# A change to a kernel

A Trainium2 kernel in Tile. Each change is traced through the code before it is run; then its result is given, and at the end why.

## The inputs

From the reference program:

~~~python
D_MODEL = 1024
BATCH = 1
SEQ = 1024
DEPTH = 2
CTX_LEN = 256
GRID_W = 64
HEAD_DIM = 64
D_MIX = D_MODEL
D_LRU = D_MIX // 2
LRU_BLOCKS = D_LRU // HEAD_DIM
LRU_BLOCK = D_LRU // LRU_BLOCKS
LRU_CONV_W = 4
LRU_PAD = (2, 1)
LRU_C = 8.0
GA_HEADS = D_MIX // 4 // HEAD_DIM
GA_KV = GA_HEADS // 2
WA_HEADS = D_MIX // 4 // HEAD_DIM
WA_KV = WA_HEADS // 2
WINDOW = 128
Q_BLOCK = 128
D_FF = 2816
FFN_CONV_W = 3
FFN_PAD = (1, 1)
ROPE_BASE = 10000.0
EPS = 1e-6
NEG_INF = -1e30
ATTN_SCALE = HEAD_DIM ** -0.5
IN_SPLITS = (D_LRU, D_LRU, GA_HEADS * HEAD_DIM, GA_KV * HEAD_DIM, GA_KV * HEAD_DIM,
             WA_HEADS * HEAD_DIM, WA_KV * HEAD_DIM, WA_KV * HEAD_DIM)
D_IN = sum(IN_SPLITS)
kernel_name = "hymba_style_rglru_gqa_swa_convffn_dit"
_drawn_inputs = setup_inputs
def setup_inputs(seed: int = 0) -> dict:
    key = jax.random.key(seed)
    ks = jax.random.split(key, 26)
    f32 = jnp.float32
    def nrm(k, shape, s):
        return jax.random.normal(k, shape, f32) * s
    u = jax.random.uniform(ks[12], (DEPTH, 2, D_LRU), f32, 0.9, 0.999)
    a0 = u ** (1.0 / LRU_C)
    lam = jnp.log(a0) - jnp.log1p(-a0)
    return {
        "x": nrm(ks[0], (BATCH, SEQ, D_MODEL), 1.0),
        "c": nrm(ks[1], (BATCH, D_MODEL), 1.0),
        "ctx": nrm(ks[2], (BATCH, CTX_LEN, D_MODEL), 1.0),
        "c_ctx": nrm(ks[3], (D_MODEL,), 1.0),
        "w_mod": nrm(ks[4], (DEPTH, D_MODEL, 6 * D_MODEL), 0.5 * D_MODEL ** -0.5),
        "b_mod": nrm(ks[5], (DEPTH, 6 * D_MODEL), 0.02),
        "norm1_g": 1.0 + nrm(ks[6], (DEPTH, D_MODEL), 0.05),
        "w_in": nrm(ks[7], (DEPTH, D_MODEL, D_IN), D_MODEL ** -0.5),
        "lru_conv_w": nrm(ks[8], (DEPTH, LRU_CONV_W, D_LRU), LRU_CONV_W ** -0.5),
        "lru_conv_b": nrm(ks[9], (DEPTH, D_LRU), 0.01),
        "lru_w_a": nrm(ks[10], (DEPTH, 2, LRU_BLOCKS, LRU_BLOCK, LRU_BLOCK), LRU_BLOCK ** -0.5),
        "lru_b_a": nrm(ks[11], (DEPTH, 2, D_LRU), 0.01),
        "lru_w_x": nrm(ks[13], (DEPTH, 2, LRU_BLOCKS, LRU_BLOCK, LRU_BLOCK), LRU_BLOCK ** -0.5),
        "lru_b_x": nrm(ks[14], (DEPTH, 2, D_LRU), 0.01),
        "lru_lam": lam,
        "ga_q_norm_g": 1.0 + nrm(ks[15], (DEPTH, HEAD_DIM), 0.05),
        "ga_k_norm_g": 1.0 + nrm(ks[16], (DEPTH, HEAD_DIM), 0.05),
        "wa_sink": nrm(ks[17], (DEPTH, WA_HEADS), 0.5),
        "w_out": nrm(ks[18], (DEPTH, D_MIX, D_MODEL), D_MIX ** -0.5),
        "norm2_g": 1.0 + nrm(ks[19], (DEPTH, D_MODEL), 0.05),
        "w_up": nrm(ks[20], (DEPTH, D_MODEL, 2 * D_FF), D_MODEL ** -0.5),
        "ffn_conv_w": nrm(ks[21], (DEPTH, FFN_CONV_W, 2 * D_FF), FFN_CONV_W ** -0.5),
        "ffn_conv_b": nrm(ks[22], (DEPTH, 2 * D_FF), 0.01),
        "w_down": nrm(ks[23], (DEPTH, D_FF, D_MODEL), D_FF ** -0.5),
        "final_norm_g": 1.0 + nrm(ks[24], (D_MODEL,), 0.05),
    }
def setup_inputs(seed=0):
    import zlib
    import numpy as np
    out = dict(_drawn_inputs(seed))
    spreads = {}
    factors = {'lru_b_a': 45.345,
     'lru_b_x': 24.375,
     'ga_q_norm_g': 8.0,
     'ga_k_norm_g': 8.0,
     'wa_sink': 64.0,
     'norm2_g': 3.007,
     'ffn_conv_b': 8.0}
    for name, (base, spread) in spreads.items():
        noise = np.random.default_rng([zlib.crc32(name.encode()), seed]).standard_normal(out[name].shape)
        drawn = base * np.exp(spread * noise) if base else spread * noise
        out[name] = jnp.asarray(drawn.astype(out[name].dtype))
    for name, factor in factors.items():
        out[name] = (out[name] * factor).astype(out[name].dtype)
    return out
~~~

## The kernel

This version passes the check below. Parts that the changes do not touch are left out, as marked.

~~~python
import math
from contextlib import ExitStack
import numpy as np
import concourse.bass as bass
import concourse.tile as tile
from concourse import mybir
F32 = mybir.dt.float32
F32R = mybir.dt.float32r
BF16 = mybir.dt.bfloat16
AF = mybir.ActivationFunctionType
OP = mybir.AluOpType
AX = mybir.AxisListType
P = 128
D = 1024
KT = D // P
SEQ = 1024
CTX = 256
TOK = SEQ + CTX
DEPTH = 2
HD = 64
DFF = 2816
NH = DFF // P
EPS = 1e-6
CHUNKS = {"c": (0, CTX), "A": (CTX, 512), "B": (CTX + 512, 512), "B0": (CTX + 512, 256), "B1": (CTX + 768, 256)}
PAD = 1288
PC, PL = 2, 260
NROW = 116
O_N1, O_N2, O_CW, O_CB, O_BA, O_BX, O_LAM, O_BM, O_FG = 0, 8, 16, 32, 36, 44, 52, 60, 108
SB0 = 16640
SB_END = 229368
class Region:
    def __init__(self, b, base, size):
        self.b, self.base, self.size, self.at = b, base, size, 0
    def take(self, name, shape, dtype=F32):
        t = self.b.sb(name, shape, dtype, self.base + self.at)
        n = int(np.prod(shape[1:])) * (2 if dtype == BF16 else 4)
# ... lines 37 to 42 stand in the diff
        self.n = 0
        self.ps_i = {}
    def sb(self, name, shape, dtype, off):
        self.n += 1
        return self.nc.alloc_sbuf_tensor_at(f"{name}_{self.n}", list(shape), dtype, offset=off).ap()
    def bank(self, ring):
        i = self.ps_i.get(ring, 0)
        self.ps_i[ring] = i + 1
        return self.banks[ring[i % len(ring)]]
    def act(self, out, in_, func=AF.Copy, **kw):
        return self.nc.scalar.activation(out, in_, func, **kw)
    def mm(self, out, lhsT, rhs, start, stop):
        return self.nc.tensor.matmul(out, lhsT, rhs, start=start, stop=stop)
    def tr(self, out, in_, n=P):
        return self.nc.tensor.transpose(out, in_, self.ident[:n, :n])
    def stt(self, out, in0, scalar, in1, op0, op1, eng=None):
        return (eng or self.nc.vector).scalar_tensor_tensor(out, in0, scalar, in1, op0=op0, op1=op1)
    def split(self, hi, lo, src, pool_lo=False):
        self.act(hi, src)
        if pool_lo:
            self.nc.gpsimd.tensor_tensor(lo, src, hi.bitcast(F32), op=OP.subtract)
        else:
            self.nc.vector.tensor_sub(lo, src, hi.bitcast(F32))
    def gemm(self, out, terms):
        n = len(terms) * 3
        i = 0
        for (wh, wl), (xh, xl) in terms:
            for a, b in ((wh, xh), (wh, xl), (wl, xh)):
                self.mm(out, a, b, i == 0, i == n - 1)
                i += 1
    def layout(self):
        at = SB0
        def reg(size):
            nonlocal at
            r = Region(self, at, size)
            at += size
# ... lines 79 to 90 stand in the diff
        if off is None:
            off = self.W0 + (self.w_i % 6) * 4096
            self.w_i += 1
        return self.sb("w", [P, 1024], F32R, off)
    def rawslot(self):
        t = self.sb("raw", [P, 1024], F32, self.R0 + (self.r_i % 2) * 4096)
        self.r_i += 1
        return t
    def weight(self, src, kk, n, offs=(None, None), pool_lo=True):
        raw = self.rawslot()
        self.nc.sync.dma_start(raw.rearrange("p (k n) -> p k n", k=kk), src)
        hi, lo = self.wslot(offs[0]), self.wslot(offs[1])
        self.split(hi, lo, raw, pool_lo=pool_lo)
        return hi.rearrange("p (k n) -> p k n", k=kk), lo.rearrange("p (k n) -> p k n", k=kk)
    def xtile(self, k, ch):
        if ch == "c":
            t = self.sb("ac", [P, 2, CTX], F32R, self.A0 + (32 + k) * 2048)
            return t[:, 0], t[:, 1]
        i = (0 if ch == "A" else 16) + 2 * k
        return tuple(self.sb("a", [P, 512], F32R, self.A0 + (i + j) * 2048) for j in range(2))
    def xlo(self, k, ch):
        if ch == "c":
            return self.A0 + (32 + k) * 2048 + 1024
        return self.A0 + ((0 if ch == "A" else 16) + 2 * k + 1) * 2048
    def new_x(self, chunks):
        return {ch: [self.xtile(k, ch) for k in range(KT)] for ch in chunks}
    def constants(self):
        nc, io, rc = self.nc, self.io, self.rc
        cst = self.sb("cst", [P, 516 + 128], F32, self.X0)
        nc.sync.dma_start(cst, io["cst"])
        self.ident = rc.take("ident", [P, P])
        nc.vector.tensor_copy(self.ident, cst[:, 0:128])
        self.identb = rc.take("identb", [P, P], BF16)
        nc.vector.tensor_copy(self.identb, cst[:, 0:128])
        self.masks = rc.take("masks", [P, 4, P], BF16)
        nc.vector.tensor_copy(self.masks.rearrange("p a b -> p (a b)"), cst[:, 128:640])
        self.bm = rc.take("bm", [P, 4])
        nc.vector.tensor_copy(self.bm, cst[:, 640:644])
        self.ones = rc.take("ones", [P, 1])
        nc.vector.memset(self.ones, 1.0)
        self.ones32 = rc.take("ones32", [P, 32])
        nc.vector.memset(self.ones32, 1.0)
        self.epsc = rc.take("epsc", [P, 1])
        nc.vector.memset(self.epsc, EPS)
        self.rope_at = rc.base + rc.at
        rc.take("rope", [P, 8, 2, HD])
        self.pcol = [rc.take("pcol", [P, NROW]) for _ in range(DEPTH)]
        self.fcol = [rc.take("fcol", [P, 4, 44]) for _ in range(DEPTH)]
        self.mod = [rc.take("mod", [P, 6, 2, KT]) for _ in range(DEPTH)]
        self.gs = [rc.take("gs", [P, 2, 2, KT]) for _ in range(DEPTH)]
        self.cond = rc.take("cond", [P, KT, 32])
        self.lcol = rc.take("lcol", [P, DEPTH, 4, 8])
        self.qkg = [rc.take("qkg", [P, 2, HD]) for _ in range(DEPTH)]
        self.sink = [rc.take("sink", [P, 4]) for _ in range(DEPTH)]
        self.small = [rc.take("small", [P, 60]) for _ in range(4)]
        self.mt = [rc.take("mt", [P, 32]) for _ in range(3)]
    def load_x(self, ch):
        nc, io = self.nc, self.io
        c0, n = CHUNKS[ch]
# ... lines 150 to 165 left out
    def htiles(self):
        return [self.sb("h", [P, TOK], F32, self.H0 + k * 5120) for k in range(KT)]
# ... lines 168 to 171 left out
    def params_early(self):
        nc, io = self.nc, self.io
# ... lines 174 to 176 left out
        ps = self.bank((6,))
# ... lines 178 to 180 left out
    def params_load(self, l, o):
        nc, io = self.nc, self.io
        ra = self.sb("ra", [NROW, P], F32, o)
        rows = [(io["norm1_g"][l], O_N1, 8), (io["norm2_g"][l], O_N2, 8),
# ... lines 185 to 203 left out
        ps = self.bank((4,))
        self.tr(ps[:, :NROW], ra, NROW)
        self.act(self.pcol[l], ps[:, :NROW])
        ps = self.bank((5,))
# ... lines 208 to 235 left out
    def mod_step(self, l, step, raw=None):
        nc = self.nc
        j, k = divmod(step, KT)
        if raw is None:
            raw = self.rawslot()
# ... lines 241 to 251 left out
        ps = self.bank((6,))
# ... lines 253 to 264 left out
    def mod_rows(self, l, js, width, bufs):
        nc = self.nc
        pc = self.pcol[l]
        todo, raws = [], {}
        for j in js:
            cs = range(2 if j < 2 or l < DEPTH - 1 else 1)
            w = width // len(cs)
            todo += [(j, cs, w, c0, k) for c0 in range(0, D, w) for k in range(KT)]
        def load(i):
            if i >= len(todo):
                return
            j, cs, w, c0, k = todo[i]
            raws[i] = self.sb("mraw", [P, w], F32, bufs[i % len(bufs)])
            nc.sync.dma_start(raws[i], self.io["w_mod"][l][k * P:(k + 1) * P, j * D + c0:j * D + c0 + w])
        for i in range(len(bufs)):
            load(i)
        for i, (j, cs, w, c0, k) in enumerate(todo):
            yield
            raw = raws.pop(i)
            if k == 0:
                acc = [self.sb("macc", [P, w], F32, self.rope_at + 4 * w * c) for c in cs]
            for c in cs:
                col = self.cond[:, k, c:c + 1]
                if k == 0:
                    nc.vector.tensor_scalar(acc[c], raw, col, None, op0=OP.mult)
                else:
                    self.stt(acc[c], raw, col, acc[c], OP.mult, OP.add)
            load(i + len(bufs))
            if k < KT - 1:
                continue
            yield
            yield
            ng = w // P
            ps = self.bank((7,))
            for c in cs:
                for g in range(4):
                    o = (g % ng) * P
                    nc.tensor.matmul(ps[32 * g:32 * g + 32, c * P:(c + 1) * P], self.ones32,
                                     acc[c][:, o:o + P], start=True, stop=True, tile_position=(0, 32 * g))
            s = self.sb("ms", [P, 256], F32, self.rope_at)[:, :P * len(cs)]
            nc.vector.tensor_copy(s, ps[:, :P * len(cs)])
            yield
            ps = self.bank((7,))
            n0 = c0 // P
            for c in cs:
                self.tr(ps[:, c * P:(c + 1) * P], s[:, c * P:(c + 1) * P])
            for c in cs:
                v = ps[:, c * P:(c + 1) * P].rearrange("p (g r) -> p r g", g=4)[:, 0, :ng]
                m = self.mod[l][:, j, c, n0:n0 + ng]
                nc.vector.tensor_tensor(m, v, pc[:, O_BM + 8 * j + n0:O_BM + 8 * j + n0 + ng], op=OP.add)
                if j in (1, 4):
                    q = (O_N1 if j == 1 else O_N2) + n0
                    self.stt(self.gs[l][:, j // 4, c, n0:n0 + ng], m, 1.0, pc[:, q:q + ng], OP.add, OP.mult)
    def mod_fill(self):
        for s in (*range(16, 32), *range(40, 48)):
            self.mod_step(0, s, self.sb("mraw", [P, 1024], F32, self.X0 + 35872) if s < 32 else None)
            yield
    def rstd_from(self, out, v, t):
# ... lines 323 to 325 left out
        nc.vector.tensor_tensor(t, out, out, op=OP.mult)
        nc.vector.tensor_tensor(t, t, v, op=OP.mult)
        nc.vector.tensor_scalar(t, t, -0.5, 1.5, op0=OP.mult, op1=OP.add)
        nc.vector.tensor_tensor(out, out, t, op=OP.mult)
    def stats_add(self, ch, k):
        nc = self.nc
        c0, n = CHUNKS[ch]
        src = self.h[k][:, c0:c0 + n]
        if k < 2:
            acc = self.sb("acc", [P, n], F32, self.T0 + 2048 * k)
# ... lines 336 to 342 stand in the diff
            else:
                nc.vector.tensor_add(self.acc[0], self.acc[0], sq)
            if k == 6:
                nc.vector.tensor_add(self.acc[0], self.acc[0], self.acc[1])
    def stats_fin(self, ch):
        nc = self.nc
        n = CHUNKS[ch][1]
        nb = n // P
        ps = self.bank((6,))
        for b in range(nb):
            self.mm(ps[:, b:b + 1], self.acc[0][:, b * P:(b + 1) * P], self.ones, True, True)
        s = self.small[{"A": 0, "B": 1, "c": 2, "B0": 1, "B1": 2}[ch]]
        v, y, t = s[:, 0:nb], s[:, 8:8 + nb], s[:, 16:16 + nb]
# ... lines 356 to 368 stand in the diff
            self.stt(t, self.h[k][:, c0:c0 + n], self.gs[l][:, w, c, k:k + 1], bc[:, :n], OP.mult, OP.mult)
            hi, lo = x[k]
            if k in (2, 5):
                self.act(t, t, AF.Identity, bias=sh)
                self.act(hi, t)
                nc.gpsimd.tensor_tensor(lo, t, hi.bitcast(F32), op=OP.subtract)
                continue
            self.act(hi, t, AF.Identity, bias=sh)
            self.stt(lo, t, sh, hi.bitcast(F32), OP.add, OP.subtract)
    def stats(self, ch):
        for k in range(KT):
            self.stats_add(ch, k)
        return self.stats_fin(ch)
    def norm(self, l, w, ch, x):
        self.norm_apply(l, w, ch, x, self.stats(ch))
    def load_bd(self, l):
# ... lines 385 to 387 left out
        for a, name in ((0, "lru_w_a"), (1, "lru_w_x")):
            for o in range(2):
                for d in range(2):
                    src = self.io[name][l, d].rearrange("(t o) c e -> o c t e", o=2)[o]
                    nc.sync.dma_start(bd[64 * o:64 * o + 64, a, d, :, 64 * o:64 * o + 64], src)
        self.bd = bd
    def proj(self, l, i, ch, x, w, ring):
        n = CHUNKS[ch][1]
        ps = self.bank(ring)
        self.gemm(ps[:, :n], [((w[0][:, k], w[1][:, k]), x[ch][k]) for k in range(KT)])
        return i, ch, ps[:, :n]
    def lru_evac(self, l, i, ch, ps):
        ct, gate = divmod(i, 2)
        c0, n = CHUNKS[ch]
        if not gate:
            r = self.lru_raw(ct)
            p0 = PC if ch == "c" else PL + c0 - CTX
            self.act(r[:, p0:p0 + n], ps)
        else:
            self.act(self.lru_gate(ct)[:, c0:c0 + n], ps, AF.Gelu_apprx_tanh)
    def lslot(self, i, w=TOK):
        return self.sb("lru", [P, w], F32, self.X0 + i * 5120 + (32 if i else 0))
    def lru_raw(self, ct):
        if ct not in self.raws:
            r = self.raws[ct] = self.lslot(0, PAD)
            for a, b in ((0, 2), (258, 260), (1284, 1286)):
                self.nc.gpsimd.memset(r[:, a:b], 0.0)
        return self.raws[ct]
# ... lines 416 to 419 left out
    def lru_conv(self, l, ct):
        pc = self.pcol[l]
        r = self.raws[ct]
        u = self.lslot(1)
        cw = lambda i: pc[:, O_CW + 4 * i + ct:O_CW + 4 * i + ct + 1]
        for p0, c0, n in ((PC, 0, CTX), (PL, CTX, SEQ)):
            self.act(u[:, c0:c0 + n], r[:, p0:p0 + n], AF.Identity, bias=pc[:, O_CB + ct:O_CB + ct + 1],
                     scale=cw(2))
# ... lines 428 to 430 left out
    def lru(self, l, ct, u):
# ... lines 432 to 434 left out
        for d in range(2):
            j = 4 * d + ct
            A, B, C = (self.lslot(3 + (self.lru_i + q) % 4) for q in range(3))
# ... lines 438 to 462 left out
        c0 = 0 if l < DEPTH - 1 else CTX
# ... lines 464 to 468 left out
    def lru_weight(self, l, i, pool_lo=True):
# ... lines 470 to 474 left out
    def in_proj(self, l, x, wc, fillers):
        nc, io = self.nc, self.io
        need = l < DEPTH - 1
        win = io["w_in"][l].rearrange("(k p) n -> p k n", p=P)
        self.raws, self.gates, self.ya, self.lru_i = {}, {}, {}, 0
# ... lines 480 to 486 left out
        def load(grp):
            ex = {1: (self.X0, self.X0 + 35872), 3: (self.X0 + 10240, self.X0 + 14336)}
            wp[grp] = [self.weight(win[:, 4 * q:4 * q + 4, 1024 + 256 * grp:1280 + 256 * grp], 4, 256,
                                   ex[grp] if q and grp in ex else (None, None), pool_lo=grp != 1)
                       for q in range(2)]
        done = set()
        for ct in range(4):
            for i in (2 * ct, 2 * ct + 1):
# ... lines 495 to 498 left out
                for ch in ("A", "B", "c"):
                    if ch == "c" and i % 2 and not need:
                        continue
                    for i2 in ((0, 1, 2) if (i, ch) == (0, "A") else (i,)):
                        if (i2, ch) not in done:
                            done.add((i2, ch))
                            ps = self.proj(l, i2, ch, x, wc[i2], (i2,) if (i, ch) == (0, "A") else (3, 0, 1, 2))
                            if (ct, i2) == (0, 2):
                                late = ps
# ... lines 508 to 524 left out
        self.gk, self.gv = hs(6, [P, 10, P]), hs(7, [P, 10, P])
        for grp in range(4):
# ... lines 527 to 530 left out
            for tt in range(10):
# ... lines 532 to 537 left out
                for k in range(KT):
                    ah, al = (z[:, o:o + P] for z in x[ch][k])
                    wh, wl = (z[:, k % 4] for z in wp[grp][k // 4])
# ... lines 541 to 558 left out
        for _ in fillers:
            pass
    def rms_heads(self, l):
# ... lines 562 to 568 left out
        for i, (x, nh, o, n) in enumerate(sets):
            m = n * nh
            sq = self.sb("sq", [P, 512], F32, self.RT + 2048 * (i % self.RN))
# ... lines 572 to 590 left out
    def apply_rope(self, xs, nh):
        nc = self.nc
        i = 0
        for x, t, n in xs:
# ... lines 595 to 598 left out
            bc = lambda z, w: z.unsqueeze(2).to_broadcast([P, n, nh, w])
# ... lines 600 to 630 left out
        return self.sb("t2", [P, 512], dtype, self.TT + 2048 * (self.t2_i % 2))
    def prologue(self, l, kind, g, q, ctxq, unit):
# ... lines 633 to 641 left out
        for b in range(2):
            tt = b if ctxq else 2 + 2 * q + b
# ... lines 644 to 647 left out
        ps = self.bank((6, 7))
# ... lines 649 to 657 left out
        mt = self.mt[i]
        nkb = 1 if ctxq else 3 if not win else 2
        for h in range(2):
            for b in range(2):
# ... lines 662 to 666 left out
                else:
                    j = 2 * q + b
                    lo, hi = max(j - 1, 0), min(j + 1, 7)
# ... lines 670 to 696 left out
        ps = self.bank((6, 7))
# ... lines 698 to 702 left out
    def main(self, l, kind, g, q, ctxq, unit, mix, tick):
# ... lines 704 to 719 left out
        late = []
# ... lines 721 to 754 left out
        for _ in self.pend:
            pass
        self.pend = self.finish(kind, g, q, ctxq, O, late, mix)
    def finish(self, kind, g, q, ctxq, O, late, mix):
# ... lines 759 to 773 left out
        ch, o = ("c", 0) if ctxq else ("A", q * 256) if q < 2 else ("B", (q - 2) * 256)
        hi, lo = mix[ch][k]
# ... lines 776 to 790 left out
        self.units = []
# ... lines 792 to 802 left out
    def prep_all(self, l):
        for un in self.units:
# ... lines 805 to 809 left out
            unit = {"kv": self.kvs[idx]}
# ... lines 811 to 814 left out
    def attention(self, l, mix):
        units = self.units
        self.RT, self.RN = self.A0 + 30 * 2048, 2
        side = iter(())
        steps = 9
        def tick(left):
            i = self.cur
            next(side, None)
            if self.ready >= min(i + 3, len(units)):
                return
            need = (i + 2 - self.ready) * steps - self.done
            if i + 2 < len(units) and units[i + 1][:2] != units[i][:2]:
                need += 4
            for _ in range(max(2, -(-need // (left + 1)))):
                if self.ready >= min(i + 3, len(units)):
                    return
                r = self.ready
                with self.tc.high_priority(200):
                    next(self.preps, None)
                self.done = 0 if self.ready > r else self.done + 1
        self.done = 0
        for i, un in enumerate(units):
            self.cur = i
            while self.ready <= i:
                next(self.preps)
                self.done = 0
            self.main(l, *un, self.state[i], mix, tick)
            if i < 4:
                self.mix_lru(l, i, mix)
            if i == 4:
                side = self.load_window(l)
            if i == len(units) // 2 - 3:
                for _ in side:
                    pass
        for _ in self.pend:
            pass
    def mix_lru(self, l, ct, mix):
        for ch in mix:
            c0, n = CHUNKS[ch]
            hi, lo = mix[ch][ct]
            self.split(hi, lo, self.ya[ct][:, c0:c0 + n])
    def load_window(self, l):
# ... lines 857 to 864 left out
        nc.sync.dma_start(self.wq[0][:, q0:], self.wsp[0, q0:5].rearrange("t p n -> p t n"))
        nc.sync.dma_start(self.wq[1], self.wsp[0, 5:].rearrange("t p n -> p t n"))
        yield
        for w in ((self.wk[:, 2:6], 2, 4), (self.wk[:, 6:10], 6, 4)):
            self.apply_rope([w], 2)
            yield
        for t, n in ((2, 2), (4, 1), (5, 2), (7, 2), (9, 1)):
            self.apply_rope([(self.wq[t // 5][:, t % 5:t % 5 + n], t, n)], 4)
            yield
    def out_proj(self, l, mix, chunks):
# ... lines 875 to 880 stand in the diff
        def one(n, ch, w):
            c0, m = CHUNKS[ch]
            ps = self.bank((0, 1, 2, 3))[:, :m]
# ... lines 884 to 894 stand in the diff
                next(rows, None)
# ... lines 896 to 1003 stand in the diff
        t0 = c0 // P - 2
        fg = self.pcol[0]
        hg = []
        for k in range(KT):
            self.stats_add(ch, k)
            t = self.sb("hg", [P, 512], F32, self.A0 + 2048 * (k + (0 if ch == "A" else 8)) + (1024 if ch == "B1" else 0))
            t = t[:, :n]
            self.act(t, self.h[k][:, c0:c0 + n], AF.Copy, scale=fg[:, O_FG + k:O_FG + k + 1])
            hg.append(t)
        out = [self.sb("ot", [P, D], F32, self.A0 + 2048 * (16 + 2 * (t0 + b))) for b in range(n // P)]
        for half in range(2):
            for b in range(n // P):
                ps = self.bank((4, 5, 7))
                for q in range(4):
                    self.tr(ps[:, q * P:(q + 1) * P], hg[4 * half + q][:, b * P:(b + 1) * P])
                self.act(out[b][:, half * 512:half * 512 + 512], ps)
        y = self.stats_fin(ch)
        for b in range(n // P):
            o = out[b]
            nc.vector.tensor_scalar(o, o, y[:, b:b + 1], None, op0=OP.mult)
            r0 = c0 - CTX + b * P
            nc.sync.dma_start(self.io["out"][0, r0:r0 + P, :], o)
    def build(self, ctx):
        tc, nc, io = self.tc, self.nc, self.io
        pp = ctx.enter_context(tc.tile_pool(name="ps", bufs=1, space=bass.MemoryType.PSUM))
# ... lines 1029 to 1041 stand in the diff
        for k in range(KT):
            self.stats_add("A", k)
        loads = self.params_load(0, self.X0 + 4608)
        for s in range(16):
            next(loads, None)
            next(loads, None)
            if s == 7:
                for _ in loads:
                    pass
            self.mod_step(0, s, self.sb("mraw", [P, 1024], F32, self.X0 + 8704 + 4096 * (s % 5)))
            if s == 8:
                y = self.stats_fin("A")
            if s == 7:
                self.lru_cols(0)
        first = self.first_weights(0)
        x = self.new_x(("A", "B", "c"))
        self.norm_apply(0, 0, "A", x["A"], y)
        self.load_x("B")
        self.norm(0, 0, "B", x["B"])
        self.load_x("c")
        self.norm(0, 0, "c", x["c"])
        self.load_rope()
        for l in range(DEPTH):
            need = l < DEPTH - 1
            chunks = ("A", "B", "c") if need else ("A", "B")
            if l:
                first = self.first_weights(l)
# ... lines 1069 to 1079 stand in the diff
                self.load_rope()
            else:
                last(lambda ch: self.final(ch))
def host_constants():
    cst = np.zeros((P, 644), np.float32)
    cst[:, :128] = np.eye(P, dtype=np.float32)
    r, c = np.meshgrid(np.arange(P), np.arange(P), indexing="ij")
    neg = np.float32(-1e30)
    cst[:, 128:256] = np.where(c > r, neg, np.float32(0))
    cst[:, 256:512] = neg
# ... lines 1090 to 1093 left out
    t = np.arange(SEQ)
# ... lines 1095 to 1099 left out
_INS = ["x", "c", "ctx", "c_ctx", "w_mod", "b_mod", "norm1_g", "w_in", "lru_conv_w", "lru_conv_b", "lru_w_a",
        "lru_b_a", "lru_w_x", "lru_b_x", "lru_lam", "ga_q_norm_g", "ga_k_norm_g", "wa_sink", "w_out", "norm2_g",
        "w_up", "ffn_conv_w", "ffn_conv_b", "w_down", "final_norm_g"]
def kernel(**inputs):
# ... lines 1104 to 1106 left out
    arrays, io = {}, {}
    for name, a in [(n, inputs[n]) for n in _INS] + list(host_constants().items()):
        a = np.ascontiguousarray(a)
        arrays[f"in_{name}"] = a
        io[name] = nc.dram_tensor(f"in_{name}", a.shape, mybir.dt.from_np(a.dtype), kind="ExternalInput").ap()
    io["out"] = nc.dram_tensor("out_0", (1, SEQ, D), F32, kind="ExternalOutput").ap()
    with tile.TileContext(nc) as tc, ExitStack() as ctx:
        Builder(tc, io).build(ctx)
    r = run_bass_kernel_spmd(nc, [arrays], core_ids=[0])
    return r.results[0]["out_0"]
~~~

## The check

Each version is built for the chip and then run in the instruction-level simulator with its race detector on. The run must end, and the outputs must be finite and agree with the reference within bounds. A version can fail by a data race, a semaphore race, a deadlock, NaN or inf, wrong values, a read of memory that it has not written, or a refusal by the build. The simulator fills memory that was never written with NaN and refuses most reads of bytes that still belong to an earlier tile. Tile gives a tile its slot at its first write; tiles of one tag take their slots in the order in which the code first writes them, while other ready work may be reordered; a deadlock over slots is found when the kernel is built.

## Change 1, to the kernel above

~~~diff
--- before.py
+++ after.py
@@ -37,6 +37,212 @@
         self.at += (n + 31) // 32 * 32
         assert self.at <= self.size, (name, self.at, self.size)
         return t
+class UpProj:
+    RING = (0, 1, 2, 3, 4, 5, 6)
+    def __init__(self, b, l, chunks):
+        self.b, self.l = b, l
+        self.cs = "c" in chunks
+        S = lambda i: b.A0 + 16384 * i
+        two = lambda i: [(S(i) + 4096 * k, S(i) + 4096 * k + 2048) for k in range(4)]
+        at = {"11": two(0), "21": two(1), "t3": two(2), "t2": two(3), "22": two(7),
+              "t1": [(S(6) + 2048 * k, S(5) + 2048 * k) for k in range(4)],
+              "t4": [(S(6) + 8192 + 2048 * k, S(5) + 8192 + 2048 * k) for k in range(4)]}
+        self.x = {n: [tuple(b.sb("x" + n, [P, 512], F32R, o) for o in os) for os in v] for n, v in at.items()}
+        self.f = {n: [b.sb("x" + n, [P, 512], F32, os[1]) for os in v] for n, v in at.items()}
+        self.xc = [b.xtile(k, "c") for k in range(KT)]
+        self.units = [b.W0 + 4096 * (i - 4) for i in range(10)]
+        if not self.cs:
+            self.units += [S(4) + 4096 * i for i in range(4)]
+        self.u = 4
+        self.w = {}
+        self.late = []
+        self.wup = b.io["w_up"][l].rearrange("(k p) n -> p k n", p=P)
+        b.ps_i.pop(self.RING, None)
+        o = S(8)
+        self.fr = [b.sb("fr", [P, PAD], F32, o + 5152 * j) for j in range(2)]
+        self.cv = [b.sb("cv", [P, PAD], F32, o + 5152 * (2 + j)) for j in range(2)]
+        self.p1 = [b.sb("p1", [P, 512], F32, o + 5152 * 4 + 2048 * j) for j in range(2)]
+    def norm(self, ch):
+        b, nc, l = self.b, self.b.nc, self.l
+        ahead = self.ahead() if ch == "B" else iter(())
+        for k in range(KT):
+            b.stats_add(ch, k)
+        next(ahead, None)
+        y = b.stats_fin(ch)
+        next(ahead, None)
+        if ch == "c":
+            return b.norm_apply(l, 1, ch, self.xc, y)
+        c0, n = CHUNKS[ch]
+        bc = b.rstd_rows(ch, y)
+        for _ in ahead:
+            pass
+        sh = lambda k: b.mod[l][:, 3, 0, k:k + 1]
+        def scaled(t, k):
+            b.stt(t, b.h[k][:, c0:c0 + n], b.gs[l][:, 1, 0, k:k + 1], bc, OP.mult, OP.mult)
+        def both(name, k, t, s):
+            hi, lo = self.x[name][k]
+            b.act(hi, t, AF.Identity, bias=s)
+            b.stt(lo, t, s, hi.bitcast(F32), OP.add, OP.subtract)
+        f = self.f
+        if ch == "A":
+            for k in range(KT):
+                t = f["t1"][k] if k < 4 else f["t4"][k - 4]
+                scaled(t, k)
+                both("11" if k < 4 else "21", k % 4, t, sh(k))
+            return
+        d = b.mt[2][:, 16:20]
+        nc.vector.tensor_tensor(d, b.mod[l][:, 3, 0, 4:8], b.mod[l][:, 3, 0, 0:4], op=OP.subtract)
+        for k in range(4):
+            t1, t2, t3, t4, x2 = (f[q][k] for q in ("t1", "t2", "t3", "t4", "22"))
+            scaled(t3, k)
+            nc.vector.tensor_tensor(t1, t3, t1, op=OP.subtract)
+            scaled(x2, k + 4)
+            b.stt(t2, x2, sh(k + 4), t1, OP.add, OP.subtract)
+            b.stt(t3, x2, d[:, k:k + 1], t3, OP.add, OP.subtract)
+            b.stt(t4, t4, sh(k + 4), t2, OP.add, OP.subtract)
+            both("22", k, x2, sh(k + 4))
+            for t in ("t2", "t3", "t4", "t1"):
+                hi, lo = self.x[t][k]
+                b.split(hi, lo, f[t][k], pool_lo=t in ("t1", "t4"))
+    def unit(self):
+        o = self.units[self.u % len(self.units)]
+        self.u += 1
+        return o
+    def load(self, j, z, k0, k1, o):
+        t = z * NH + j
+        raw = self.b.sb("wr", [P, k1 - k0, P], F32, o)
+        self.b.nc.sync.dma_start(raw, self.wup[:, k0:k1, t * P:(t + 1) * P])
+        return raw
+    def pair(self, k, o, oh):
+        return [self.b.sb("w", [P, k, P], F32R, q) for q in (oh, o)]
+    def plain(self, j, z):
+        k0 = 0 if z == 0 or self.cs else 4
+        o = self.unit()
+        oh = self.unit() if k0 == 0 else o + 2048
+        raw = self.load(j, z, k0, 8, o)
+        hi, lo = self.pair(8 - k0, o, oh)
+        self.b.split(hi, lo, raw, pool_lo=True)
+        for k in range(k0 // 4, 2):
+            q = 4 * k - k0
+            self.w[j, "gv"[z] + str(k + 1)] = hi[:, q:q + 4], lo[:, q:q + 4]
+    def sums_g(self, j):
+        o = self.unit()
+        self.sg = self.load(j, 0, 0, 8, o), o, self.unit()
+    def sums_v(self, j):
+        b, nc = self.b, self.b.nc
+        o = self.unit()
+        v, oh = self.load(j, 1, 0, 8, o), self.unit()
+        g, og, ogh = self.sg
+        tt = lambda e, out, x, y, op: e.tensor_tensor(out, x, y, op=op)
+        tt(nc.vector, v[:, 4:], v[:, :4], v[:, 4:], OP.add)
+        tt(nc.gpsimd, v[:, :4], g[:, :4], v[:, :4], OP.subtract)
+        tt(nc.vector, g[:, :4], v[:, 4:], g[:, :4], OP.subtract)
+        tt(nc.gpsimd, g[:, 4:], g[:, 4:], g[:, :4], OP.subtract)
+        for raw, r, h, names in ((g, og, ogh, ("s2", "s4")), (v, o, oh, ("s3", "s1"))):
+            hi, lo = self.pair(8, r, h)
+            b.split(hi, lo, raw, pool_lo=True)
+            for q, n in enumerate(names):
+                self.w[j, n] = hi[:, 4 * q:4 * q + 4], lo[:, 4 * q:4 * q + 4]
+    def mm(self, j, w, x):
+        ps = self.b.bank(self.RING)
+        wh, wl = self.w[j, w]
+        self.b.gemm(ps, [((wh[:, k], wl[:, k]), self.x[x][k]) for k in range(4)])
+        return ps
+    def context(self, j, z):
+        if not self.cs:
+            return lambda: None
+        ps = self.b.bank(self.RING)[:, :256]
+        self.b.gemm(ps, [((wh[:, k], wl[:, k]), self.xc[4 * q + k])
+                         for q in range(2) for wh, wl in (self.w[j, "gv"[z] + str(q + 1)],) for k in range(4)])
+        return lambda: self.b.act(self.fr[z][:, PC:PC + 256], ps)
+    WHAT = {1: ("g1", "11"), 2: ("g2", "21"), 6: ("s2", "t2"), 3: ("s4", "22"), 7: ("s3", "t3"), 4: ("v2", "t4"),
+            5: ("s1", "t1")}
+    def part(self, j, n):
+        b, nc = self.b, self.b.nc
+        w, x = self.WHAT[n]
+        ps = b.bank(self.RING)
+        wh, wl = self.w[j, w]
+        b.gemm(ps, [((wh[:, k], wl[:, k]), self.x[x][k]) for k in range(4)])
+        gA, gB = (self.fr[0][:, PL + 512 * i:PL + 512 * i + 512] for i in range(2))
+        vA, vB = (self.fr[1][:, PL + 512 * i:PL + 512 * i + 512] for i in range(2))
+        u = self.p1[j % 2]
+        def take():
+            add = lambda out, y: nc.vector.tensor_tensor(out, ps, y, op=OP.add)
+            if n == 1:
+                b.act(u, ps)
+            elif n == 5:
+                add(gB, gB)
+                add(vB, vB)
+            else:
+                add(*{2: (gA, u), 6: (u, u), 3: (gB, u), 7: (vB, u), 4: (vA, vB)}[n])
+        return take
+    def ahead(self):
+        for j, n in ((0, 1), (1, 1), (0, 2), (1, 2)):
+            self.late.append(self.context(0, n - 1) if self.cs and j else self.part(j, n))
+            yield
+    def early(self):
+        self.plain(0, 0)
+        self.plain(0, 1)
+        if not self.cs:
+            self.plain(1, 0)
+    def conv(self, j, z):
+        b, fc = self.b, self.b.fcol[self.l]
+        a0, a1 = (PC if self.cs else PL), PL + SEQ
+        t = z * NH + j
+        c, r = self.cv[z], self.fr[z]
+        b.act(c[:, a0:a1], r[:, a0:a1], AF.Identity, scale=fc[:, 1, t:t + 1], bias=fc[:, 3, t:t + 1])
+        b.stt(c[:, a0:a1], r[:, a0 - 1:a1 - 1], fc[:, 0, t:t + 1], c[:, a0:a1], OP.mult, OP.add)
+        b.stt(c[:, a0:a1], r[:, a0 + 1:a1 + 1], fc[:, 2, t:t + 1], c[:, a0:a1], OP.mult, OP.add)
+        if z == 0:
+            return b.act(c[:, a0:a1], c[:, a0:a1], AF.Silu)
+        g = self.cv[0]
+        b.nc.vector.tensor_mul(g[:, a0:a1], g[:, a0:a1], c[:, a0:a1])
+        b.nc.sync.dma_start(b.ysp[j][:, a0 - PC:a1 - PC], g[:, a0:a1])
+    def run(self, fillers):
+        b = self.b
+        for r in self.fr:
+            for p, q in ((0, 2), (258, 260), (1284, 1286)):
+                b.nc.gpsimd.memset(r[:, p:q], 0.0)
+        def fill(n):
+            for _ in range(n):
+                next(fillers, None)
+        n = 4 if self.cs else 3
+        for take in self.late[:n]:
+            take()
+        for j in range(NH):
+            if j == 1:
+                for take in self.late[n:]:
+                    take()
+            if j > (0 if self.cs else 1):
+                self.part(j, 1)()
+                self.context(j, 0)()
+                self.part(j, 2)()
+            if j:
+                self.plain(j, 1)
+            if (self.cs or j) and j < NH - 1:
+                self.plain(j + 1, 0)
+            if j == 0:
+                self.sums_g(0)
+                self.sums_v(0)
+            if j < NH - 1:
+                self.sums_g(j + 1)
+            fill(2)
+            self.part(j, 6)()
+            self.part(j, 3)()
+            if 0 < j < NH - 1:
+                self.sums_v(j + 1)
+            fill(2)
+            self.part(j, 7)()
+            self.part(j, 4)()
+            if j == 0:
+                self.sums_v(1)
+            else:
+                self.context(j, 1)()
+            fill(2)
+            self.part(j, 5)()
+            fill(2)
+            self.conv(j, 0)
+            self.conv(j, 1)
 class Builder:
     def __init__(self, tc, io):
         self.tc, self.nc, self.io = tc, tc.nc, io
@@ -79,12 +285,11 @@
             return r
         self.rc = reg(15840)
         self.A0 = at; at += 40 * 2048
+        self.X0 = at; at += 8 * 5152
+        self.R0 = at; at += 2 * 4096
         self.H0 = at; at += 8 * 5120
         self.W0 = at; at += 6 * 4096
-        self.R0 = at; at += 2 * 4096
-        self.X0 = at
-        self.XS = SB_END - at
-        assert self.XS >= 8 * 5152, self.XS
+        assert at <= SB_END, at
         self.w_i = 0
         self.r_i = 0
     def wslot(self, off=None):
@@ -336,7 +541,7 @@
             self.act(acc, src, AF.Square)
             self.acc = [acc] if k == 0 else self.acc + [acc]
         else:
-            sq = self.sb("sq", [P, n], F32, self.T0 + 2048 * (2 + k % 3))
+            sq = self.sb("sq", [P, n], F32, self.T0 + 2048 * (2 + k % self.TN))
             self.act(sq, src, AF.Square)
             if k in (3, 5):
                 nc.gpsimd.tensor_tensor(self.acc[1], self.acc[1], sq, op=OP.add)
@@ -356,13 +561,17 @@
         nc.vector.tensor_scalar(v, ps[:, :nb], 1.0 / D, EPS, op0=OP.mult, op1=OP.add)
         self.rstd_from(y, v, t)
         return y
-    def norm_apply(self, l, w, ch, x, y):
-        nc = self.nc
-        c0, n = CHUNKS[ch]
-        c = 1 if ch == "c" else 0
+    def rstd_rows(self, ch, y):
+        n = CHUNKS[ch][1]
         bc = self.bank((4, 5))
         for b in range(n // P):
             self.tr(bc[:, b * P:(b + 1) * P], y[:, b:b + 1].to_broadcast([P, P]))
+        return bc
+    def norm_apply(self, l, w, ch, x, y):
+        nc = self.nc
+        c0, n = CHUNKS[ch]
+        c = 1 if ch == "c" else 0
+        bc = self.rstd_rows(ch, y)
         for k in range(KT):
             t = self.sb("nt", [P, n], F32, self.xlo(k, ch))
             sh = self.mod[l][:, 3 * w, c, k:k + 1]
@@ -875,6 +1084,7 @@
         nc, io = self.nc, self.io
         wout = io["w_out"][l].rearrange("(k p) n -> p k n", p=P)
         c0 = 0 if "c" in chunks else CTX
+        chunks = [ch for ch in ("c", "A", "B") if ch in chunks]
         self.h = self.htiles()
         for k in range(KT):
             nc.sync.dma_start(self.h[k][:, c0:], self.hsp[k][:, c0:])
@@ -884,11 +1094,13 @@
             self.gemm(ps, [((w[0][:, k], w[1][:, k]), mix[ch][k]) for k in range(KT)])
             hv = self.h[n][:, c0:c0 + m]
             self.stt(hv, ps, self.mod[l][:, 2, 1 if ch == "c" else 0, n:n + 1], hv, OP.mult, OP.add)
+        def spill(n):
+            nc.sync.dma_start(self.hsp[n][:, c0:], self.h[n][:, c0:])
         rows = iter(())
         for n in range(5):
             w = self.weight(wout[:, :, n * P:(n + 1) * P], 8, P, pool_lo=n > 1)
             if n == 0 and l == 0:
-                rows = self.mod_rows(l, (4,), 1024, [self.MS0] + [self.X0 + 24576 + 2048 * q for q in range(3)])
+                rows = self.mod_rows(l, (4,), 1024, [self.MS0] + [self.X0 + 2048 * q for q in range(3)])
             for ch in chunks:
                 one(n, ch, w)
                 next(rows, None)
@@ -896,108 +1108,91 @@
         for _ in rows:
             pass
         ws = [self.weight(wout[:, :, n * P:(n + 1) * P], 8, P,
-                          tuple(self.X0 + 4096 * (2 * (n - 5) + j) for j in range(2))) for n in range(5, 8)]
-        x = self.new_x(chunks)
+                          tuple(self.X0 + 16384 + 4096 * (2 * (n - 5) + j) for j in range(2))) for n in range(5, 8)]
+        for n in range(5):
+            spill(n)
+        up = UpProj(self, l, chunks)
+        self.T0, self.TN = self.X0 + 40960, 2
         for ch in chunks:
             for n in range(5, 8):
                 one(n, ch, ws[n - 5])
-            self.norm(l, 1, ch, x[ch])
-        return x
-    def ffn(self, l, x, chunks, fillers):
+            if ch == "A":
+                up.early()
+            up.norm(ch)
+        for n in range(5, 8):
+            spill(n)
+        self.T0, self.TN = self.X0 + 30944, 3
+        return up
+    def down_proj(self, l, chunks):
         nc, io = self.nc, self.io
         cs = "c" in chunks
-        wup = io["w_up"][l].rearrange("(k p) n -> p k n", p=P)
-        wdn = io["w_down"][l]
-        fc = self.fcol[l]
-        X = self.X0
-        raws = [self.sb("fr", [P, PAD], F32, X + (4 + j) * 5152) for j in range(2)]
-        for r in raws:
-            for a, b in ((0, 2), (258, 260), (1284, 1286)):
-                nc.gpsimd.memset(r[:, a:b], 0.0)
-        a0 = PC if cs else PL
-        a1 = PL + SEQ
-        order = ("A", "B", "c") if cs else ("A", "B")
-        ys, cv = {}, {}
-        def fetch(j, z):
-            if z < 2:
-                t = z * NH + j
-                return self.weight(wup[:, :, t * P:(t + 1) * P], 8, P)
-            raw = self.rawslot()
-            nc.sync.dma_start(raw, wdn[j * P:(j + 1) * P, :])
-            hi, lo = self.wslot(), self.wslot()
-            self.split(hi, lo, raw, pool_lo=True)
-            return hi, lo
-        stages = [(j, z) for j in range(NH) for z in (0, 1)]
-        for j in range(NH - 3):
-            stages.insert(3 * j + 4, (j, 2))
-        stages += [(j, 2) for j in range(NH - 3, NH)]
-        got = {}
-        def weights(j, z):
-            i = stages.index((j, z))
-            for s in stages[i:i + 2]:
-                if s not in got:
-                    got[s] = fetch(*s)
-            return got[j, z]
-        def up(j, z):
-            wh, wl = weights(j, z)
-            for ch in order:
-                c0, n = CHUNKS[ch]
-                ps = self.bank((0, 1, 2, 3))[:, :n]
-                self.gemm(ps, [((wh[:, k], wl[:, k]), x[ch][k]) for k in range(KT)])
-                p0 = PC if ch == "c" else PL + c0 - CTX
-                self.act(raws[z][:, p0:p0 + n], ps)
-        def conv(j, z):
-            t = z * NH + j
-            c = self.sb("cv", [P, PAD], F32, X + (6 + z) * 5152)
-            r = raws[z]
-            self.act(c[:, a0:a1], r[:, a0:a1], AF.Identity, scale=fc[:, 1, t:t + 1], bias=fc[:, 3, t:t + 1])
-            self.stt(c[:, a0:a1], r[:, a0 - 1:a1 - 1], fc[:, 0, t:t + 1], c[:, a0:a1], OP.mult, OP.add)
-            self.stt(c[:, a0:a1], r[:, a0 + 1:a1 + 1], fc[:, 2, t:t + 1], c[:, a0:a1], OP.mult, OP.add)
-            cv[j, z] = c[:, a0:a1]
-            if z == 0:
-                self.act(cv[j, 0], cv[j, 0], AF.Silu)
-                return
-            g = cv[j, 0]
-            nc.vector.tensor_mul(g, g, cv[j, 1])
-            yo = X + 2 * (j % 2) * 5152 if j < NH - 1 else self.A0 + 32 * 2048
-            yh, yl = (self.sb("y", [P, PAD], F32R, yo + q * 5152) for q in range(2))
-            self.split(yh[:, a0:a1], yl[:, a0:a1], g)
-            ys[j] = (yh, yl)
-        def add(ps, n, ch):
-            c0, m = CHUNKS[ch]
-            hv = self.h[n][:, c0:c0 + m]
-            self.stt(hv, ps, self.mod[l][:, 5, 1 if ch == "c" else 0, n:n + 1], hv, OP.mult, OP.add)
+        a0, a1 = (PC if cs else PL), PL + SEQ
+        A, X = self.A0, self.X0
+        wspots = (A + 49152, A + 57344, X + 20608, X + 28800, X + 36992, self.W0)
+        ys, ws, accs = {}, {}, {}
+        def fetch(j):
+            o = X + 10304 * (j - 20) if j >= 20 else A + 10304 * (j % 4)
+            yh, yl = (self.sb("y", [P, PAD], F32R, o + 5152 * q) for q in range(2))
+            raw = self.sb("yr", [P, PAD], F32, o + 5152)
+            nc.sync.dma_start(raw[:, a0:a1], self.ysp[j][:, a0 - PC:a1 - PC])
+            o = A + 65536 + 8192 * (j - 20) if j >= 20 else wspots[j % 6]
+            wh, wl = (self.sb("w", [P, D], F32R, o + 4096 * q) for q in range(2))
+            wr = self.sb("wr", [P, D], F32, o + 4096)
+            nc.sync.dma_start(wr, io["w_down"][l][j * P:(j + 1) * P, :])
+            self.split(wh, wl, wr, pool_lo=True)
+            self.split(yh[:, a0:a1], yl[:, a0:a1], raw[:, a0:a1])
+            ys[j], ws[j] = (yh, yl), (wh, wl)
         def term(j, n, ch):
             c0, m = CHUNKS[ch]
             p0 = PC if ch == "c" else PL + c0 - CTX
-            hi, lo = got[j, 2]
-            yh, yl = ys[j]
-            return (hi[:, n * P:(n + 1) * P], lo[:, n * P:(n + 1) * P]), (yh[:, p0:p0 + m], yl[:, p0:p0 + m])
-        def down(js, parts, ring, after=None):
-            for j in js:
-                weights(j, 2)
+            (wh, wl), (yh, yl) = ws[j], ys[j]
+            return (wh[:, n * P:(n + 1) * P], wl[:, n * P:(n + 1) * P]), (yh[:, p0:p0 + m], yl[:, p0:p0 + m])
+        def acc(n, ch):
+            if ch == "c":
+                o = X + 16384 + 1024 * n if n < 4 else A + 41216 + 1024 * (n - 4)
+            else:
+                o = (A + 65536 if ch == "A" else X) + 2048 * n
+            if (n, ch) not in accs:
+                accs[n, ch] = self.sb("da", [P, CHUNKS[ch][1]], F32, o)
+            return accs[n, ch]
+        def group(js, parts, ring, evac):
             for ch in parts:
+                c0, m = CHUNKS[ch]
+                g = self.mod[l][:, 5, 1 if ch == "c" else 0]
                 for n in range(KT):
-                    ps = self.bank(ring[ch] if after else ring)[:, :CHUNKS[ch][1]]
+                    ps = self.bank(ring[ch] if isinstance(ring, dict) else ring)[:, :m]
                     self.gemm(ps, [term(j, n, ch) for j in js])
-                    add(ps, n, ch)
-                    if n in (1, 4, 7):
-                        next(fillers, None)
-                if after is not None:
-                    after(ch)
-        for j in range(NH):
-            up(j, 0)
-            conv(j, 0)
-            up(j, 1)
-            if j == NH - 1:
-                conv(j, 1)
-            if 0 < j < NH - 2:
-                down((j - 1,), order, (4, 5, 6))
-            if j < NH - 1:
-                conv(j, 1)
-        down((NH - 3,), order, (0, 1, 2, 3, 4, 5))
-        ring = {ch: (3, 7) if ch == "c" else (0, 1, 2, 3, 7) for ch in CHUNKS}
-        return lambda after: down((NH - 2, NH - 1), order if cs else ("A", "B0", "B1"), ring, after)
+                    evac(n, ch, ps, g[:, n:n + 1], self.h[n][:, c0:c0 + m])
+                yield ch
+        def first(n, ch, ps, g, hv):
+            self.act(acc(n, ch), ps, AF.Copy, scale=g)
+        def add(n, ch, ps, g, hv):
+            self.stt(hv, ps, g, hv, OP.mult, OP.add)
+        order = ("A", "B", "c") if cs else ("A", "B")
+        fetch(0)
+        fetch(1)
+        self.h = self.htiles()
+        for q in range(0, NH - 2, 2):
+            fetch(q + 2)
+            fetch(q + 3)
+            if q == 0:
+                for ch in order:
+                    c0, m = CHUNKS[ch]
+                    for k in range(KT):
+                        nc.sync.dma_start(self.h[k][:, c0:c0 + m], self.hsp[k][:, c0:c0 + m])
+            for ch in group((q, q + 1), order, (0, 1, 2, 3, 4, 5, 6), first if q == 0 else add):
+                if q:
+                    continue
+                c0, m = CHUNKS[ch]
+                for n in range(KT):
+                    hv = self.h[n][:, c0:c0 + m]
+                    eng = nc.vector if ch == "A" else nc.gpsimd
+                    eng.tensor_tensor(hv, hv, acc(n, ch), op=OP.add)
+        def last(after):
+            ring = {ch: (3, 7) if ch == "c" else (0, 1, 2, 3, 7) for ch in CHUNKS}
+            for ch in group((NH - 2, NH - 1), order if cs else ("A", "B0", "B1"), ring, add):
+                after(ch)
+        return last
     def final(self, ch):
         nc = self.nc
         c0, n = CHUNKS[ch]
@@ -1029,13 +1224,14 @@
         self.banks = [pp.tile([P, 512], F32, name=f"bank{i}", tag=f"bank{i}") for i in range(8)]
         self.hsp = nc.dram_tensor("h_spill", [KT, P, TOK], F32).ap()
         self.wsp = nc.dram_tensor("w_spill", [2, 10, P, 256], F32).ap()
+        self.ysp = nc.dram_tensor("y_spill", [NH, P, PL + SEQ - PC], F32).ap()
         self.layout()
         self.constants()
         self.mr = [self.rc.take("mr", [P, 4, 2], F32R) for _ in range(3)]
         self.MS0 = self.rc.base + self.rc.at
         self.rc.at += 2048
         assert self.rc.at <= self.rc.size, self.rc.at
-        self.T0 = self.X0 + 30944
+        self.T0, self.TN = self.X0 + 30944, 3
         self.params_early()
         self.h = self.htiles()
         self.load_x("A")
@@ -1069,11 +1265,12 @@
             self.in_proj(l, x, first, self.mod_fill() if l == 0 else iter(()))
             mix = self.new_x(chunks)
             self.attention(l, mix)
-            x = self.out_proj(l, mix, chunks)
+            up = self.out_proj(l, mix, chunks)
             fill = self.mod_rows(l + 1, range(6), 512, (self.MS0, self.rope_at + 2048)) if need else iter(())
-            last = self.ffn(l, x, chunks, fill)
+            up.run(fill)
             for _ in fill:
                 pass
+            last = self.down_proj(l, chunks)
             if need:
                 x = self.new_x(("A", "B", "c"))
                 last(lambda ch: self.norm(l + 1, 0, ch, x[ch]))
~~~

### Trace

1. Diff in order.
 - `UpProj` is new: seven-product up-projection, tiles at `S(i)=A0+16384*i`, a ring of 4096-byte `units`, PSUM ring 0..6.
 - `layout` reorders to A0, X0, R0, H0, W0.
 - `stats_add` takes `self.TN` scratch slots. `rstd_rows` is cut out of `norm_apply`.
 - `out_proj` takes chunks in order c, A, B, spills h to `hsp`, moves `ws` to X0+16384 and `mod_rows` buffers to X0.
 - `ffn` is replaced by `up.run`, DRAM `ysp` and `down_proj`.
 - `build` adds `ysp` and `TN`.

2. Space, in bytes. A0=16640+15840=32480, X0=114400, R0=155616, H0=163808, W0=204768, end=229344, limit 229368. S(5)=X0, S(6)=X0+16384, S(7)=X0+32768, S(8)=163552, which is above X0 and 256 bytes below H0. `fr`, `cv`, `p1` take 4*5152+4096=24704, ending at 188256. Units 0..3 begin at W0-16384=188384. Units 4..9 end at 229344. Everything fits, with no overlap between these sets.

3. Does the new X0 size break an old user? `lslot(6)` ends at X0+35872 and the `ex` weights at X0+39968. T0 with TN=3 ends at 30944+10240=41184, under 41216. Left-out lines place the attention tiles and could use `XS` or adjacency. Those lines are not printed, so nothing is claimed for them.

4. Are h values destroyed before the norms finish? `early` takes units 4..7 for l=0 and 4..8 for l=1, all at or above W0. `fr`, `p1` and `cv` are first written in `run`, after `spill(5..7)`. `self.late` holds the evacuations back, so the early products write PSUM only. h[0..4] is spilled after its last update. All eight tiles therefore reach `hsp` before units 0..3 or `fr` cover them. Tile tracks WAR through the aliased bytes.

5. `out_proj` aliasing. `mod_rows` buffers are 2048 bytes each (w=512) at X0..X0+6144, and are drained before `UpProj`. `ws` is X0+16384..40960. T0=X0+40960 with TN=2 ends at X0+49152. Chunk A writes f["t1"] and f["t4"] at X0..16384, plus S(0) and S(1), which is mix A after its last matmul. Chunk B writes S(2), S(3) (mix B), S(6) and S(7) (over `ws` and the stats scratch). All of its `one` calls and `stats_fin` come first. Chunk c only replaces mix c in place. Closed.

6. Algebra. After A, t1=X11 and t4=X21, both without shift. In B: t1=X12-X11 (the equal shift cancels); t2=(x2+sh)-t1=X22-T1; t3=x2+d-t3=X22-X12 with shifts since d=sh(k+4)-sh(k); t4=X21-T2. Weights: v[4:]=v1+v2=S1; v[:4]=g1-v1=S3; g[:4]=S1-g1=S2; g[4:]=g2-S2=S4. Names (s2,s4) and (s3,s1) fit these halves.

7. Combination. gA=P1+P2; u=P1+P6; gB=u+P3+P5; vB=u+P7, then vA=vB+P4, then vB+=P5. The sign of P4 looks reversed: the usual form subtracts it. Here T4 is X21-T2, the negated usual one, so adding is right. Part 4 runs before part 5, so vA sees U3 alone. Part 2 reads u before part 6 changes it.

8. Unit ring for l=0 (10 slots). plain(0,0) 4,5; plain(0,1) 6,7; plain(1,0) 8,9; sums_g(0) 0,1; sums_v(0) 2,3; sums_g(1) 4,5, whose g weights served only matmuls issued in `ahead`. After part(0,4), sums_v(1) takes 6,7. j=1: parts 1, 2 and context use 8,9, then plain(1,1) 8,9; plain(2,0) 0,1; sums_g(2) 2,3; after parts 6 and 3, sums_v(2) 4,5. j=2: plain(2,1) 6,7; plain(3,0) 8,9; sums_g(3) 0,1; sums_v(3) 2,3. Each slot's last reader is earlier in code. At j=21 no next block is fetched, and sums_v(21) ran at j=20.

9. Unit ring for l=1 (14 slots): 4,5 | 6 | 7,8, then 9,10; 11,12; 13,0; 1,2; j=1: 3; 4,5; 6,7; 8,9. Slots 7,8 held plain(1,0), whose parts (1,1) and (1,2) were issued in `ahead`. Seven per j in a ring of 14 repeats cleanly. The half-unit `plain` puts hi at o+2048 and names only "v2", and v1 is not needed without context.

10. PSUM. The ring counter is popped, so `ahead` uses banks 0..3, `bc` 4 or 5, `stats_fin` 6, fillers 7. For l=1 the fourth late product stays in bank 3. Iteration 0 uses 4,5,6,0,1; at j=1 the take empties bank 3 before part(1,6) in bank 2 and part(1,3) in bank 3. Could a held bank be overwritten? It could not. p1[1] likewise waits untouched through j=0.

11. Unwritten columns? `fr` pads 0:2, 258:260 and 1284:1286 are memset in each `run`. Conv reads 1..1284 for l=0 and 259..1284 for l=1. `ysp` width is 1282 and a1-PC=1282. Fetch reads the same a0..a1 slice that conv wrote, so no NaN enters.

12. `down_proj`. y slots A+10304*(j%4) end at A+41216; the c accumulators at A+41216..45312 come before `wspots` A+49152. B accumulators are X..16384, c X+16384..20480, the weight spot X+20608. X+36992+8192=45184 stays below H0. A accumulators end at A+81920. y20,21 and w20,21 reuse accumulator bytes at q=18, after q=0 consumed them. fetch(q+2) reuses the y slot of q-2, already multiplied. h comes from `hsp` after spilling, columns c0 on.

13. The last group with `after`: y at X..20608, weights at A+65536..81920. norm A writes A0..32768, B up to 65536, and c last, after its own products. Its scratch begins at X+30944. `final` writes up to A0+65536. No live operand is hit.

14. Operand legality: `add` has one PSUM input, GpSimd calls have only SBUF operands, matmul operands are written as F32R, and outputs are at most 512 columns. The Trainium skill's PSUM page limits a matmul output to one bank, which holds. Two DMAs are ordered only by completion semaphores, per its DMA page; `ysp` write then read is a dependency for Tile to wait on, as for `hsp`.

15. Precision: the sums enlarge operands by small factors while the three-term split keeps low parts. No large cancellation is evident, though it adds some error.

16. Forecast: nothing printed fails. The riskiest new access is the deferred bank 3 and p1[1] in layer 1, closed by the take at `if j == 1` ahead of part(1,6). Left over are the unseen attention placement under the new layout and numerical margin. A pass is expected.

Verdict before the run: it passes the check (chance of passing: 84 in 100).

### Result

The version passed the check. It also gave the right result on a Trainium2 chip.

## Why change 1 passed

A near version read memory that it had not written, or went out of bounds:

~~~text
RuntimeError: Attempt to read data for sbuf tensor da_1565_11666 (id: 1570) accessed memory that's potentially conflicting with
  - da_1557_11632 (line 249, 
~~~

From that version to this one:

~~~diff
--- before.py
+++ after.py
@@ -207,7 +207,11 @@
             for _ in range(n):
                 next(fillers, None)
-        for take in self.late:
+        n = 4 if self.cs else 3
+        for take in self.late[:n]:
             take()
         for j in range(NH):
+            if j == 1:
+                for take in self.late[n:]:
+                    take()
             if j > (0 if self.cs else 1):
                 self.part(j, 1)()
@@ -1126,5 +1130,5 @@
         A, X = self.A0, self.X0
         wspots = (A + 49152, A + 57344, X + 20608, X + 28800, X + 36992, self.W0)
-        ys, ws = {}, {}
+        ys, ws, accs = {}, {}, {}
         def fetch(j):
             o = X + 10304 * (j - 20) if j >= 20 else A + 10304 * (j % 4)
@@ -1149,5 +1153,7 @@
             else:
                 o = (A + 65536 if ch == "A" else X) + 2048 * n
-            return self.sb("da", [P, CHUNKS[ch][1]], F32, o)
+            if (n, ch) not in accs:
+                accs[n, ch] = self.sb("da", [P, CHUNKS[ch][1]], F32, o)
+            return accs[n, ch]
         def group(js, parts, ring, evac):
             for ch in parts:
~~~

The place most easily broken is the accumulator in `down_proj`. `first` writes `acc(n, ch)` with an activation, and the loop after the group calls `acc(n, ch)` again to add it into `hv`. In the near version, each call made a new tensor by `self.sb("da", ...)` at the same bytes. For chunk A, eight calls in `first` wrote the tensors, and the ninth call, for n=0, made a new name that nobody had written.

The message fits: `da_1565` minus `da_1557` is 8, which is KT, and no other `sb` call lies between. It names a reader and, as the conflict, the writer of the same n. The difference is 8 for every n and chunk, so the message does not say which pair it is; n=0 of chunk A is the first in code order.

`if (n, ch) not in accs:` hands the same tensor to writer and reader, so the read finds its own tensor's bytes. The deciding rule comes from the message and the check: bytes belong to the tensor that wrote them. Elsewhere the change reuses handles or writes before reading, for example `self.f` and `self.x`, built once.

`accs` is local to each `down_proj` call, so layer 1 makes fresh tensors. The later reuse of those bytes by `fetch(20)` and `fetch(21)` writes before it reads.

The trace in hindsight. The pass follows from steps 4 to 14, but step 12 checked only the addresses of the accumulators ("after q=0 consumed them") and never asked whether the reader uses the tensor that was written, which is the near version's fault.

Steps 10 and 16 closed bank 3 but not the other reason for deferral: in layer 1 the fourth product is part(1, 2), whose take writes `gA`. Taken before j=0 it would replace block 0's `gA` ahead of `conv(0, 0)`. That outcome is not run.

Step 3 rested on left-out attention lines and step 15 on a guess about precision. The simulator pass and the separate chip run settle both for the inputs tested.

To carry over. Where a helper makes a tensor at a fixed offset on each call, check that writer and later reader share one handle, not merely one address. Where an evacuation is deferred, check its destination's pending readers as well as its bank.
